# A change to a kernel

A Trainium2 kernel in Tile for eight cores. Each change is traced through the code before it is run; then its result is given, and at the end why.

## The inputs

From the reference program:

~~~python
D_MODEL = 1024
BATCH = 1
SEQ = 128
DEPTH = 2
DEC_BATCH = 1
DEC_SEQ = 1024
PAST_LEN = 256
GRID_W = 64
N_EVEN = (DEPTH + 1) // 2
N_ODD = DEPTH // 2
A_WIDTH = D_MODEL // 2
HEAD_DIM = 64
N_HEADS_A = A_WIDTH // HEAD_DIM
WIN_H_MAX = 8
WIN_W = 16
B_WIDTH = D_MODEL - A_WIDTH
POOL_WINDOWS = (2, 4, 8, 16)
N_POOL = len(POOL_WINDOWS)
POOL_GROUP = B_WIDTH // N_POOL
C_WIDTH = D_MODEL
CONV_K = 31
D_FF = 2816
FFN_CONV_K = 3
N_MOD = 6
Q_BLOCK = 128
EPS = 1e-6
NEG_INF = -1e30
kernel_name = "hybrid_natten_pool_conformer_dit_step"
_drawn_inputs = setup_float32
def setup_float32(seed: int = 0) -> dict:
    key = jax.random.key(0)
    ks = jax.random.split(key, 32)
    f32 = jnp.float32
    def nrm(k, shape, s):
        return jax.random.normal(k, shape, f32) * s
    def gain(k, shape):
        return 1.0 + 0.02 * jax.random.normal(k, shape, f32)
    D = D_MODEL
    return {
        "x_prompt": nrm(ks[0], (BATCH, SEQ, D), 1.0),
        "x_sample": nrm(ks[1], (DEC_BATCH, DEC_SEQ, D), 1.0),
        "cache_k": nrm(ks[2], (DEC_BATCH, N_EVEN, PAST_LEN, N_HEADS_A, HEAD_DIM), 1.0),
        "cache_v": nrm(ks[3], (DEC_BATCH, N_EVEN, PAST_LEN, N_HEADS_A, HEAD_DIM), 1.0),
        "c": nrm(ks[4], (DEC_BATCH, D), 1.0),
        "c_ctx": nrm(ks[5], (D,), 1.0),
        "norm_mix": gain(ks[6], (DEPTH, D)),
        "norm_ffn": gain(ks[7], (DEPTH, D)),
        "w_mod": nrm(ks[8], (DEPTH, D, N_MOD * D), 0.5 * D ** -0.5),
        "b_mod": nrm(ks[9], (DEPTH, N_MOD * D), 0.02),
        "w_in_ab": nrm(ks[10], (N_EVEN, D, 3 * A_WIDTH + B_WIDTH), D ** -0.5),
        "q_gain": gain(ks[11], (N_EVEN, HEAD_DIM)),
        "k_gain": gain(ks[12], (N_EVEN, HEAD_DIM)),
        "rpb": nrm(ks[13], (N_EVEN, N_HEADS_A, 2 * WIN_H_MAX - 1, 2 * WIN_W - 1), 0.1),
        "pool_w": nrm(ks[14], (N_EVEN, N_POOL, POOL_GROUP, POOL_GROUP), POOL_GROUP ** -0.5),
        "pool_scale": gain(ks[15], (N_EVEN, B_WIDTH)),
        "w_out_ab": nrm(ks[16], (N_EVEN, A_WIDTH + B_WIDTH, D), (A_WIDTH + B_WIDTH) ** -0.5),
        "conv_pw1": nrm(ks[17], (N_ODD, D, 2 * C_WIDTH), D ** -0.5),
        "conv_dw": nrm(ks[18], (N_ODD, CONV_K, C_WIDTH), CONV_K ** -0.5),
        "conv_dw_b": nrm(ks[19], (N_ODD, C_WIDTH), 0.02),
        "conv_ln_g": gain(ks[20], (N_ODD, C_WIDTH)),
        "conv_ln_b": nrm(ks[21], (N_ODD, C_WIDTH), 0.02),
        "conv_pw2": nrm(ks[22], (N_ODD, C_WIDTH, D), C_WIDTH ** -0.5),
        "ffn_w_in": nrm(ks[23], (DEPTH, D, 2 * D_FF), D ** -0.5),
        "ffn_conv_w": nrm(ks[24], (DEPTH, FFN_CONV_K, 2 * D_FF), FFN_CONV_K ** -0.5),
        "ffn_conv_b": nrm(ks[25], (DEPTH, 2 * D_FF), 0.02),
        "ffn_w_out": nrm(ks[26], (DEPTH, D_FF, D), D_FF ** -0.5),
    }
def setup_float32(seed=0):
    import zlib
    import numpy as np
    out = dict(_drawn_inputs(seed))
    spreads = {}
    factors = {'cache_k': 16.342,
     'cache_v': 14.204,
     'norm_mix': 2.806,
     'norm_ffn': 6.423,
     'q_gain': 8.0,
     'k_gain': 9.862,
     'rpb': 64.0,
     'pool_scale': 8.0,
     'conv_dw_b': 24.15,
     'conv_ln_g': 200.0,
     'conv_ln_b': 191.179,
     'ffn_conv_b': 7.008}
    for name, (base, spread) in spreads.items():
        noise = np.random.default_rng([zlib.crc32(name.encode()), seed]).standard_normal(out[name].shape)
        drawn = base * np.exp(spread * noise) if base else spread * noise
        out[name] = __import__('jax').numpy.asarray(drawn.astype(out[name].dtype))
    for name, factor in factors.items():
        out[name] = (out[name] * factor).astype(out[name].dtype)
    return out
def setup_inputs():
    return {k: jnp.asarray(v).astype(jnp.bfloat16) for k, v in setup_float32(0).items()}
~~~

## The kernel

This version passes the check below. Parts that the changes do not touch are left out, as marked.

~~~python
import contextlib
import ml_dtypes
import numpy as np
from concourse import bass, mybir
from concourse.expressions import smax, smin
BF = mybir.dt.bfloat16
F32 = mybir.dt.float32
A = mybir.AluOpType
AF = mybir.ActivationFunctionType
ET = mybir.EngineType
G = [list(range(8))]
EPS = 1e-6
NEG = -1e30
W = 148
WI = 146
SEGS = ((0, 0, 130), (1, 130, 148))
EDGES = (0, 129, 130, 147)
ALL = ("core_a", "core_b", "hbm")
LNEXP = "natural_log_exp_and_others"
ARS = "abs_reciprocal_sqrt_and_small"
SILU = "silu_and_others"
def input_shard_spec():
    return {
        "cache_k": (None, None, None, ALL, None),
        "cache_v": (None, None, None, ALL, None),
        "rpb": (None, ALL, None, None),
        "c": (None, ALL),
        "c_ctx": (ALL,),
        "w_mod": (None, ALL, None),
    }
def band_tables():
    tab = np.zeros((4, 128, 6, 128), np.float32)
    def window(n, w):
        m = np.zeros((n, n), np.float64)
        for t in range(n):
            lo = min(max(t - w // 2, 0), n - 1)
            hi = min(max(t - w // 2 + w - 1, 0), n - 1)
            m[lo : hi + 1, t] = 1.0 / (hi - lo + 1)
            m[t, t] -= 1.0
        return m
    for g, w in enumerate((2, 4, 8, 16)):
        full = window(512, w)
        tab[g, :, 0] = full[0:128, 128:256]
        tab[g, :, 1] = full[128:256, 128:256]
        tab[g, :, 2] = full[256:384, 128:256]
        tab[g, :, 3] = full[0:128, 0:128]
        tab[g, :, 4] = full[384:512, 384:512]
        tab[g, :, 5] = window(128, w)
    return tab.astype(ml_dtypes.bfloat16)
def select_tables():
    sel = np.zeros((8, 128, 2, W), np.float32)
    for p in range(8):
        s = min(max(128 * p - 1, 0), 894)
        for j in range(130):
            c = s + j - 128 * p + 1
            if 0 <= c <= 129:
                sel[p, j % 128, j // 128, c] = 1.0
        t = min(max(16 * p - 1, 0), 110)
        for j in range(18):
            c = t + j - 16 * p + 1
            if 0 <= c <= 17:
                sel[p, 2 + j, 1, 130 + c] = 1.0
    return sel.astype(ml_dtypes.bfloat16)
def const_blob():
    col = np.arange(64)
    cs = np.clip(col - 8, 0, 48)
    ok = (col[None, :] >= cs[:, None]) & (col[None, :] < cs[:, None] + 16)
    vneg = np.where(ok, 0.0, NEG)
    flip = np.zeros((128, 128))
    flip[0:64] = np.tile(np.eye(64)[::-1], (1, 2))
    parts = [
        np.eye(128),
        np.kron(np.eye(2), np.ones((64, 64))),
        np.concatenate([vneg, vneg], 0),
        flip,
        np.tile(np.eye(32), (4, 1)),
    ]
    return np.concatenate(parts, 1).astype(ml_dtypes.bfloat16)
def kernel(tc, ins, outs):
    nc = tc.nc
    edge_np = np.ones((8, 4), np.float32)
    edge_np[0, 0] = edge_np[0, 2] = 0.0
    edge_np[7, 1] = edge_np[7, 3] = 0.0
    em_np = np.zeros((8, W), np.float32)
    for i, c in enumerate(EDGES):
        em_np[:, c] = (1.0 - edge_np[:, i]) * 1e19
    c_blob = nc.inline_tensor(const_blob(), name="c_blob")
    c_edge = nc.inline_tensor(edge_np, name="c_edge")
    c_em = nc.inline_tensor(em_np.astype(ml_dtypes.bfloat16), name="c_em")
    c_band = nc.inline_tensor(np.ascontiguousarray(np.repeat(band_tables(), 2, 0)), name="c_band")
    c_sel = nc.inline_tensor(select_tables(), name="c_sel")
    rpbs = nc.dram_tensor("rpb_pad", [15, 128], BF)
    def dep(inst, name, sync=True):
        cls = mybir.DependencyClass.Sync if sync else mybir.DependencyClass.NoSync
        tc.add_manual_dep(inst, name, mybir.DependencyInfo(cls, mybir.DependencyReason.DATA), reason="order")
    with contextlib.ExitStack() as es:
        P1 = es.enter_context(tc.sbuf_pool(name="persist", bufs=1))
        RING = es.enter_context(tc.sbuf_pool(name="ring", bufs=21))
        early = es.enter_context(contextlib.ExitStack())
        WK = early.enter_context(tc.sbuf_pool(name="work", bufs=3))
        psum = {}
        def psum_phase(name, **bufs):
            if "es" in psum:
                psum["es"].close()
            psum["es"] = contextlib.ExitStack()
            pool = psum["es"].enter_context(tc.psum_pool(name=name, bufs=8, reuse_waits="tile"))
            psum["pool"] = pool
            psum["bufs"] = bufs
        def mm(shape, dt=F32, tag="mm"):
            return psum["pool"].tile(shape, dt, tag=tag, name=tag, bufs=psum["bufs"][tag])
        def P(shape, dt, name, tag=None):
            return P1.tile(shape, dt, name=name, tag=tag or name)
        es.enter_context(tc.manual_schedule(engines={ET.PE}))
        ordered = es.enter_context(contextlib.ExitStack())
        ordered.enter_context(tc.manual_schedule(engines={ET.Activation, ET.DVE}))
        psum_phase("psA", mm=8)
        wq = []
        gates = []
        smalls = []
        def wload(srcs):
            t = RING.tile([128, 8, 256], BF, tag="w", name="w")
            for dst, src in srcs(t):
# ... lines 123 to 127 left out
                gates.clear()
                wq.append(last.ins.name)
            for _ in range(min(2, len(smalls))):
                smalls.pop(0)()
            return t
        def kchunk(src2d, c0, k0=0, nk=8):
            def f(t):
                cols = slice(c0, c0 + 256) if isinstance(c0, int) else bass.ds(c0, 256)
                v = src2d[k0 * 128 : (k0 + nk) * 128, cols].rearrange("(k p) n -> p k n", p=128)
                yield t[:, 0:4, :], v[:, 0:4, :]
                yield t[:, 4:nk, :], v[:, 4:nk, :]
            return wload(f)
        def mchunk(l, c0, parts=2):
            def f(t):
                v, n = t[:].rearrange("p k n -> p (k n)"), 2048 // parts
                for i in range(parts):
                    yield v[:, i * n : i * n + n], ins["w_mod"][l, :, c0 + i * n : c0 + i * n + n]
            return wload(f)
        rows = {}
        def rowset(name, n):
            t = P([n, 128], BF, "row_" + name)
            state = [0]
            def add(eng, key, ap2d):
                m = ap2d.shape[0]
                eng.dma_start(out=t[state[0] : state[0] + m, :], in_=ap2d)
                rows[key] = (name, state[0])
                state[0] += m
            return t, add
        def kp(ap):
            return ap.rearrange("l (k p) -> (l k) p", p=128)
# ... lines 158 to 172 left out
        def table(name, *after):
            i = nc.scalar.preload_act_table_set(name)
            for a in after:
                dep(i.ins, a.ins.name, sync=False)
            return i
# ... lines 178 to 209 left out
        for l in range(2):
            fct.append((P([128, 128], BF, f"fcr0_{l}"), P([48, 128], BF, f"fcr1_{l}")))
        def load(out, in_):
            smalls.append(lambda: nc.sync.dma_start(out=out, in_=in_))
        def row(add, key, ap):
            smalls.append(lambda: add(nc.sync, key, ap))
        nc.sync.dma_start(out=rpbs[:], in_=rp[:])
        for nm in ("q_gain", "k_gain"):
# ... lines 218 to 235 left out
        def warm(n, cols=512):
            p = mm([128, 512], tag="mm" if "mm" in psum["bufs"] else "op")
            for _ in range(n):
                nc.tensor.matmul(p[:, 0:cols], ones128, ones[:, 0:cols], start=True, stop=True)
        warm(8)
        pars = {}
        def transpose_rows(name, t):
            n = t.shape[0]
            p = mm([128, n], BF, tag="mm" if "mm" in psum["bufs"] else "tp")
            nc.tensor.transpose(p[:], t[:], ident[0:n, 0:n])
            par = P([128, n], F32, "par_" + name)
            nc.vector.tensor_copy(par[:], p[:])
            pars[name] = par
        def pcol(key, i=0, n=1):
            name, r = rows[key]
            return pars[name][:, r + i : r + i + n]
# ... lines 252 to 263 left out
        def modmm(ps, i0, t, n=16):
            for m in range(n):
                nc.tensor.matmul(
                    ps[:, i0 + m, :],
                    t[:, m // 2, (m % 2) * 128 : (m % 2) * 128 + 128],
                    sc[:],
                    start=True,
                    stop=True,
                )
        def modsum(dst, every, bias, between=lambda: None):
            n = dst.shape[1]
            nc.vector.tensor_reduce(
                out=dst.rearrange("p j t -> p (j t)"),
                in_=every[:].rearrange("p r j t -> p (j t) r"),
                axis=mybir.AxisListType.X,
                op=A.add,
            )
            between()
            nc.vector.tensor_tensor(out=dst, in0=dst, in1=bias.unsqueeze(2).broadcast_to([128, n, 2]), op=A.add)
        def coll(dst, src, **kw):
            with tc.collective(replica_groups=G, shared_outs=[dst], sems=1) as cc:
                inc = cc.remote_dma_broadcast_einops(dst, src, remote_sem=cc.sems[0], **kw)
                cc.wait_inc(cc.sems[0], inc, acquire=[dst])
        def gather(dst, src, pat):
            coll(dst[:], src[:], repeat=pat)
        def a2a(dst, src):
            coll(dst[:], src[:], rearrange="R p S f -> S p R f")
        mod = [P([128, 48, 2], F32, "mod0"), P([128, 48, 2], F32, "mod1")]
        def winc(part):
            return [kchunk(ins["w_in_ab"][0], part * 512 + c * 256) for c in range(2)]
# ... lines 294 to 312 left out
        sqs = [WK.tile([128, 2, W], BF, tag="sq2", name="sq2", bufs=4) for _ in range(4)]
# ... lines 314 to 322 left out
        def rsq(dst, src, e=eps):
            return nc.scalar.activation(dst, src, AF.Abs_reciprocal_sqrt, bias=e[:])
# ... lines 325 to 328 left out
        def xnorm(k2, eng):
            eng.tensor_tensor(
                out=xr[:, 2 * k2 : 2 * k2 + 2, :],
                in0=x0[:, 2 * k2 : 2 * k2 + 2, :],
                in1=rs0[:].unsqueeze(1).broadcast_to([128, 2, W]),
                op=A.mult,
            )
# ... lines 336 to 339 left out
        for j0, n in ((0, 8), (8, 7)):
# ... lines 341 to 344 left out
            )
            pms.append((pm, j0, n))
        band = P([128, 6, 128], BF, "band")
        edge = P([128, 4], F32, "edge")
        emask = P([1, W], BF, "emask")
        modsum(mod[0][:, 0:16, :], every0, pcol("b_mod0", 0, 16), lambda: xnorm(1, nc.vector))
        xnorm(2, nc.vector)
        def mod_scale(l, chunk, gname, name):
            t = P([128, 8, 2], F32, name)
            g = pcol(gname, 8 * l, 8).unsqueeze(2).broadcast_to([128, 8, 2])
            nc.vector.scalar_tensor_tensor(
                out=t[:], in0=mod[l][:, 8 * chunk : 8 * chunk + 8, :], scalar=1.0, in1=g, op0=A.add, op1=A.mult
            )
            return t
# ... lines 359 to 362 left out
        def ctx_bc(t, k0):
            return t[:, k0 : k0 + 8, 1:2].broadcast_to([128, 8, 17])
# ... lines 365 to 398 left out
        kg = P([128, 1], F32, "kg")
        def proj(chunks, hs, mids=None):
            ps = [mm([128, 2, WI]) for _ in range(2)]
            n = len(hs) * 8
            for i in range(n):
                for f in (mids or {}).get(i, ()):
                    f()
                h, k = hs[i // 8], i % 8
                for p_, w in zip(ps, chunks):
                    for j in range(2):
                        nc.tensor.matmul(
# ... lines 410 to 417 left out
        def head_sq(ps):
            sq = WK.tile([128, 2, WI], BF, tag="qsq", name="qsq", bufs=4)
            nc.scalar.activation(sq[:], ps[:], AF.Square)
            return sq
        def head_scale(sq):
            s2 = mm([128, 2 * WI])
            nc.tensor.matmul(s2[:], blk, sq[:].rearrange("p j w -> p (j w)"), start=True, stop=True)
            rr = WK.tile([128, 2, WI], F32, tag="qr", name="qr", bufs=3)
            r = rr[:].rearrange("p j w -> p (j w)")
            head_scale.last = rsq(r, s2[:], eps64)
            return rr
        def slots(t, pair, e):
            return t[:, 4 * pair : 4 * pair + 4, :].rearrange("p (t e) w -> p t e w", e=2)[:, :, e, :]
        def k_out(pair, ps, rr):
            for e in range(2):
                o = 64 * e
                w = nc.vector.scalar_tensor_tensor(
                    out=slots(sndk, pair, e),
                    in0=ps[o : o + 64],
                    scalar=kg[o : o + 64],
                    in1=rr[o : o + 64],
                    op0=A.mult,
                    op1=A.mult,
                )
            return w
        qf = [WK.tile([128, 2, WI], F32, tag="qf", name="qf", bufs=2) for _ in range(2)]
        def q_scale(pair, ps, rr):
            nc.vector.scalar_tensor_tensor(out=qf[pair][:], in0=ps[:], scalar=qg[:], in1=rr[:], op0=A.mult, op1=A.mult)
        def q_hi(pair, copy):
            for e in range(2):
                o = 64 * e
                copy[e](slots(sndq, pair, e)[o : o + 64], qf[pair][o : o + 64])
        def q_lo(pair):
            for e in range(2):
                o, u = 64 * e, 64 - 64 * e
                w = nc.vector.tensor_tensor(
                    out=slots(sndq, pair, e)[u : u + 64],
                    in0=qf[pair][o : o + 64],
                    in1=slots(sndq, pair, e)[o : o + 64],
                    op=A.subtract,
                )
            return w
        def one(w, hs, mids=None):
            ps = mm([128, 2, WI])
            n = len(hs) * 8
# ... lines 463 to 481 left out
        kch = P([128, 2, 128], BF, "kch")
        nc.vector.tensor_scalar(out=qg[:], in0=pcol("q_gain"), scalar1=1.0, scalar2=None, op0=A.mult)
        nc.vector.tensor_scalar(out=kg[:], in0=pcol("k_gain"), scalar1=8.0, scalar2=None, op0=A.mult)
        def k_fin():
            krr = [head_scale(q) for q in ksq]
            for pair in range(2):
                k_out(pair, kps[pair], krr[pair])
        def q_fin(pair, ps, sq):
            q_scale(pair, ps, head_scale(sq))
            q_hi(pair, (nc.gpsimd.tensor_copy, nc.scalar.copy if pair else nc.gpsimd.tensor_copy))
            if pair:
                bias(1, 0)
                bias(1, 1)
            return q_lo(pair)
        def bias(i, e):
            pm, j0, n = pms[i]
            p = slice(64 * e, 64 * e + 64)
            nc.scalar.copy(mbig[p, j0 + e : j0 + e + n, :], pm[p, 0:n, :])
        q0 = one(winq[0], (h0, h0l), {5: [k_fin]})
        q0sq = head_sq(q0)
        bias(0, 0)
        cB = es.enter_context(contextlib.ExitStack())
        cc = cB.enter_context(
            tc.collective(
                replica_groups=G, shared_outs=[rcvq[:], rcvk[:], rcvv[:], everyb[:], kvall[:], rcv2[:]], sems=5
            )
        )
        inc = cc.remote_dma_broadcast_einops(
            rcvk[0:64], sndk[:], remote_sem=cc.sems[4], rearrange="R p S f -> S p R f"
        )
        cc.wait_inc(cc.sems[4], inc, acquire=[rcvk[0:64]])
        q1 = one(winq[1], (h0, h0l), {5: [lambda: q_fin(0, q0, q0sq)]})
        bias(0, 1)
        q1sq = head_sq(q1)
        snd_w = []
        vps = proj(winv, (h0,), {2: [lambda: snd_w.append(q_fin(1, q1, q1sq))]})
        inc = cc.remote_dma_broadcast_einops(rcvq[:], sndq[:], remote_sem=cc.sems[0], rearrange="R p S f -> S p R f")
        cc.wait_inc(cc.sems[0], inc, acquire=[rcvq[:]])
        for w in (
            nc.gpsimd.tensor_copy(mint[0:64, 0:8, :], mbig[0:64, 3:11, :]),
# ... lines 522 to 524 left out
        wmb = [mchunk(0, 2048)]
        wmb.append(mchunk(0, 4096))
        for pair, ps in enumerate(vps):
            for e in range(2):
                copy = nc.scalar.copy if e else nc.vector.tensor_copy
                copy(slots(sndv, pair, e)[64:128], ps[64 * e : 64 * e + 64])
        pps = proj(winp, (h0,))
        pts = []
        for pair, ps in enumerate(pps):
            pt = WK.tile([128, 2, WI], BF, tag="pt", name="pt", bufs=2)
            (nc.scalar.copy if pair else nc.vector.tensor_copy)(pt[:], ps[:])
            pts.append(pt)
        pdw = mm([128, 8, 32], BF)
        for m in range(8):
# ... lines 539 to 542 left out
        for t in range(2):
            nc.tensor.transpose(p[:, t, :], kc_raw[:, t].rearrange("p e d -> p (e d)"), ident)
        nc.scalar.copy(kch[:], p[:])
        for pair, pt in enumerate(pts):
            p2 = mm([128, 2, WI])
            for j in range(2):
                nc.tensor.matmul(p2[:, j, :], poolw[:, 2 * pair + j, :], pt[:, j, :], start=True, stop=True)
            for j in range(2):
                t = 2 * pair + j
                for e in range(2):
# ... lines 553 to 556 left out
                    else:
                        v_w = nc.vector.tensor_scalar(out=dst, in0=src, scalar1=sc_, scalar2=None, op0=A.mult)
        table(LNEXP, v_act)
        inc = cc.remote_dma_broadcast_einops(
            rcvv[:], sndv[:], remote_sem=cc.sems[1], rearrange="R p S f -> S p R f"
        )
        cc.wait_inc(cc.sems[1], inc, acquire=[rcvv[:]])
        wm1 = [mchunk(1, 2048 * j) for j in range(3)]
        psum_phase("psB", tp=2, op=2, big=2)
        woutc = []
        def woutchunk(c0):
            def f(t):
                v = ins["w_out_ab"][0, :, c0 : c0 + 256].rearrange("(w k p) n -> w p k n", w=2, p=64)
                yield t[0:64, :, :], v[0]
                yield t[64:128, :, :], v[1]
            return wload(f)
        for c in range(4):
            woutc.append(woutchunk(c * 256))
        kdup = nc.gpsimd.tensor_copy(rcvk[64:128], rcvk[0:64])
        dep(kdup.ins, snd_w[0].ins.name, sync=False)
# ... lines 577 to 582 left out
        snd2 = P([128, 8, W], BF, "snd2", tag="snd2")
        for c0, c1 in ((0, 1), (129, 131), (147, 148)):
            nc.vector.memset(snd2[:, :, c0:c1], 0.0)
        vt = P([128, 9, 192], BF, "vt", tag="gt")
        nc.gpsimd.memset(vt[:, :, 128:192], 1.0)
        def blk_info(c):
            if c == 8:
                return None, 0, 0, 0, 128
            s0 = min(max(2 * c - 4, 0), 8) // 2
            interior = 2 <= c <= 5
            nk = 576 if interior else 512
            j0 = 0 if interior else 2 * s0 - 2 * c + 7
            return interior, s0, nk, j0, nk + 256
# ... lines 596 to 612 left out
        def rowmax(c, sp):
            nmx = WK.tile([128, 1], F32, tag="nmx", name="nmx")
            nc.vector.tensor_reduce(
                out=nmx[:], in_=sp[:, 0 : blk_info(c)[4]], axis=mybir.AxisListType.X, op=A.max, negate=True
            )
            return nmx
        def expo(c, sp, nmx):
            tot = blk_info(c)[4]
            pe = WK.tile([128, 832], BF, tag="pe", name="pe")
            nc.scalar.activation(pe[:, 0:tot], sp[:, 0:tot], AF.Exp, bias=nmx[:])
            return pe
        def pieces(c):
            interior, s0, nk, jb, tot = blk_info(c)
            if c == 8:
                return [(0, 128, vt[:, 8, 64:192])]
            out = [(i * 128, 128, vt[:, s0 + i, 64:192]) for i in range(4)]
            out += [(nk + 128 * t, 128, vcr[:, t, :]) for t in range(2)]
            if interior:
                out.append((512, 64, vt[0:64, s0 + 4, 64:192]))
            return out
        def transposes(c, pe):
            pc = pieces(c)
            n = len(pc)
            tp = mm([128, 7, 128], BF, "tp")
            for i, (o, m, _) in enumerate(pc):
                nc.tensor.transpose(tp[:, i, :], pe[:, o : o + 128], ident)
            return tp, n
        def spread(a, copy):
            tp, n = a
            pT = WK.tile([128, 7, 128], BF, tag="pT", name="pT", bufs=3)
            copy(pT[:, 0:n, :], tp[:, 0:n, :])
            return pT
        def weighted(c, pT, op):
            pc = pieces(c)
            for i, (o, m, v) in enumerate(pc):
                nc.tensor.matmul(op, v, pT[0:m, i, :], start=(i == 0), stop=(i == len(pc) - 1))
        def finish(op, dst):
            k = op.shape[1]
            ln = WK.tile([128, 2, 128], F32, tag="dln", name="dln", bufs=2)
            nc.scalar.activation(ln[64:128, 0:k], op[64:128], AF.Ln)
            den = WK.tile([64, 2, 128], F32, tag="den", name="den", bufs=2)
            nc.scalar.activation(den[:, 0:k], ln[64:128, 0:k], AF.Exp, scale=-1.0)
            o, r = op[0:64], den[:, 0:k]
            if dst.shape[-1] == 16:
                o = o.rearrange("p k (r c) -> p (k r) c", c=16)
                r = r.rearrange("p k (r c) -> p (k r) c", c=16)
            return nc.vector.tensor_tensor(out=dst, in0=o, in1=r, op=A.mult)
        def pooled(b0, b1, p):
            for b in range(b0, b1):
# ... lines 662 to 667 left out
                else:
                    terms = [(b - 1, 0), (b, 1), (b + 1, 2)]
                for i, (sb, bt) in enumerate(terms):
                    nc.tensor.matmul(
                        p[:, b - b0, :], vt[:, sb, 0:64], band[:, bt, :], start=(i == 0), stop=(i == len(terms) - 1)
                    )
        def values(c0, c1, copy):
            p = mm([128, 4, 128], BF, "tp")
            for b in range(c0, c1):
                src = rcvv[:, b, 0:128] if b < 8 else vp[:].rearrange("p r c -> p (r c)")
                nc.tensor.transpose(p[:, b - c0, :], src, ident)
            copy(vt[:, c0:c1, 0:128], p[:, 0 : c1 - c0, :])
        wp = P([128, 8, 4, 8], F32, "wp")
        dep(nc.gpsimd.memset(wp[:], 0.0).ins, vp_w.ins.name, sync=False)
# ... lines 682 to 689 left out
        def diag(m):
            return nc.gpsimd.tensor_tensor(
                out=dg[:, m],
                in0=i4.unsqueeze(1).broadcast_to([128, 32, 32]),
                in1=wp[:, m].rearrange("p g i -> p (g i)").unsqueeze(2).broadcast_to([128, 32, 32]),
                op=A.mult,
            )
# ... lines 697 to 708 left out
        for i in range(9):
# ... lines 710 to 713 left out
            if i + 1 < 9:
                pe_[i + 1] = expo(i + 1, sp[i + 1], nm[i + 1])
            pT[i] = spread(tp, nc.scalar.copy if i in (1, 4, 7) else nc.vector.tensor_copy)
            if i == 0:
                values(0, 4, nc.vector.tensor_copy)
            if i == 1:
                values(4, 8, nc.scalar.copy)
            if i == 1:
                modmm(psb, 16, wmb[1])
# ... lines 723 to 727 left out
            for c in (i - 1,) if i < 8 else (7, 8):
# ... lines 729 to 739 left out
                if i == 8 and c == 7:
                    pp.append(mm([64, 5, 128], tag="big"))
                    pooled(4, 9, pp[1])
                    nc.scalar.copy(snd2[64:128, :, 131:147], pp[1][:, 4, :].rearrange("p (r c) -> p r c", c=16))
            if i == 5:
                values(8, 9, nc.scalar.copy)
                p = mm([128, 64], BF, "tp")
                nc.tensor.transpose(p[:], kc[:].rearrange("p r c -> p (r c)"), ident[0:64, 0:64])
                nc.scalar.copy(kvo[:, 0:64], p[:])
                nc.scalar.copy(kvo[:, 64:128], vt[:, 8, 64:128])
                inc = cc.remote_dma_broadcast_einops(
                    everyb[:], mineb[:], remote_sem=cc.sems[2], repeat="R p j t -> S p R j t"
                )
                inc += cc.remote_dma_broadcast_einops(
                    kvall[:], kvo[:], remote_sem=cc.sems[2], repeat="R p f -> S p R f"
                )
                cc.wait_inc(cc.sems[2], inc, acquire=[everyb[:], kvall[:]])
        nc.vector.tensor_copy(snd2[64:128, 4:8, 1:129], pp[1][:, 0:4, :])
        table(ARS)
        ordered.close()
        early.close()
        WK = es.enter_context(tc.sbuf_pool(name="work2", bufs=1))
        def halos(t):
            w = [
                nc.vector.tensor_copy(t[:, 1:8, 130:131], t[:, 0:7, 146:147]),
                nc.vector.tensor_copy(t[:, 0:7, 147:148], t[:, 1:8, 131:132]),
                nc.vector.tensor_copy(t[:, 0:7, 129:130], t[:, 1:8, 1:2]),
                nc.vector.tensor_copy(t[:, 1:8, 0:1], t[:, 0:7, 128:129]),
            ]
            gates.extend(i.ins.name for i in w)
        pre0 = [kchunk(ins["ffn_w_in"][0], c + 256 * j) for j in range(3) for c in (0, 2816)]
        assert not smalls
        halos(snd2)
        inc = cc.remote_dma_broadcast_einops(rcv2[:], snd2[:], remote_sem=cc.sems[3], rearrange="R p S f -> S p R f")
        cc.wait_inc(cc.sems[3], inc, acquire=[rcv2[:]])
        cB.close()
        trig = cc.last_trigger.ins.name
# ... lines 777 to 781 left out
        mineb1 = P([128, 48, 2], F32, "mineb1")
        nc.scalar.copy(mineb1[:], psb1[:])
        transpose_rows("c", rowc)
        fcw = []
        for l in range(2):
# ... lines 787 to 789 left out
            nc.tensor.transpose(p0[:, 128:176], fct[l][1][:], ident[0:48, 0:48])
            nc.scalar.copy(ft[:], p0[:])
            fcw.append(ft)
        em1 = P([128, 2, 2], F32, "em1")
        for side in range(2):
            i = nc.gpsimd.tensor_scalar(
                out=em1[:, side, :], in0=edge[:, side : side + 3 : 2], scalar1=-1.0, scalar2=None, op0=A.add
            )
            dep(i.ins, trig, sync=False)
        def quads(l, j):
            return fcw[l][:, 44 * j : 44 * j + 44].rearrange("p (h m) -> p m h", h=2)[:, 0:2, :]
        wsum, kedge = [], []
        for l in range(2):
# ... lines 803 to 805 left out
            nc.gpsimd.tensor_tensor(out=s_[:], in0=s_[:], in1=quads(l, 2), op=A.add)
            wsum.append(s_)
            k_ = P([128, 2, 2, 2, 2], F32, f"kedge{l}")
            for side in range(2):
                for m in range(2):
# ... lines 811 to 815 left out
                    )
            kedge.append(k_)
        warm(2)
        modsum(mod[0][:, 16:48, :], everyb, pcol("b_mod0", 16, 32))
        A0f = mod_scale(0, 4, "norm_ffn", "A0f")
        class Norm:
            def __init__(self, Asc, l, bchunk, lo, hi, masked, name):
# ... lines 823 to 825 left out
                for ty, s0, s1 in SEGS:
                    s0, s1 = max(s0, lo), min(s1, hi)
                    nc.gpsimd.tensor_copy(
                        self.Bf[:, :, s0:s1],
                        mod[l][:, 8 * bchunk : 8 * bchunk + 8, ty : ty + 1].broadcast_to([128, 8, s1 - s0]),
                    )
                if masked:
                    for i, c in enumerate(EDGES):
                        nc.gpsimd.tensor_scalar(
                            out=self.Bf[:, :, c : c + 1],
                            in0=self.Bf[:, :, c : c + 1],
                            scalar1=edge[:, i : i + 1],
                            scalar2=None,
                            op0=A.mult,
                        )
                self.ss = None
                self.sq = []
            def feed(self, x, k):
                lo, hi, n = self.lo, self.hi, self.n
                if self.ss is None:
                    self.xA = P([128, 8, W + 2], BF, "xA_" + self.name, tag="xA")
                    nc.gpsimd.tensor_copy(
# ... lines 848 to 852 left out
                sq = WK.tile([128, W], BF, tag="sqn", name="sqn", bufs=4)
                nc.scalar.activation(sq[:, 0:n], x[:, k, lo:hi], AF.Square, scale=1.0 / 32)
                for ty, s0, s1 in SEGS:
                    s0, s1 = max(s0, lo), min(s1, hi)
                    dst, src, a = self.xA[:, k, s0:s1], x[:, k, s0:s1], self.A[:, k, ty : ty + 1]
                    if k < 7 and ty == (k + 1) % 2:
                        nc.scalar.activation(dst, src, AF.Identity, scale=a)
                    else:
                        e = nc.vector if k >= 6 else nc.gpsimd
                        e.tensor_scalar(out=dst, in0=src, scalar1=a, scalar2=None, op0=A.mult)
                self.sq.append((k, sq))
            def stat(self, keep):
                while len(self.sq) > keep:
                    k, sq = self.sq.pop(0)
                    nc.tensor.matmul(
                        self.ss[:, 0 : self.n], ones128, sq[:, 0 : self.n],
                        start=(k == 0 and not self.masked), stop=(k == 7),
                    )
            def first(self, tiles, keep):
                n = self.n
                self.tiles = [mm([128, n + 2]) for _ in tiles]
                for k in range(8):
                    if k in keep:
                        self.stat(keep[k])
                    for ps, (w, c) in zip(self.tiles, tiles):
                        nc.tensor.matmul(
                            ps[:], w[:, k, c : c + 128], self.xA[:, k, self.lo : self.hi + 2],
                            start=(k == 0), stop=(k == 7),
                        )
            def finish(self):
# ... lines 883 to 886 left out
                wb = P([128, 4, 2], F32, "wb_" + self.name, tag="wb")
                for i, ps in enumerate(self.tiles):
                    nc.scalar.copy(wb[:, i, :], ps[:, n : n + 2])
                self.wb = wb
                if self.masked:
                    w4 = wb[:].rearrange("p (m h) s -> p m h s", h=2)
                    self.cb4 = P([128, 2, 2, 2], F32, "cb4_" + self.name, tag="cb4")
                    def bias():
                        nc.vector.tensor_tensor(
                            out=self.cb4[:], in0=w4, in1=wsum[self.l][:].unsqueeze(3).broadcast_to([128, 2, 2, 2]),
                            op=A.mult,
                        )
                        nc.vector.tensor_tensor(
                            out=self.cb4[:], in0=self.cb4[:],
                            in1=quads(self.l, 3).unsqueeze(3).broadcast_to([128, 2, 2, 2]), op=A.add,
                        )
# ... lines 903 to 923 left out
        def residual(dst, x, ps, m, l, chunk, plo, phi):
            for ty, s0, s1 in SEGS:
                s0, s1 = max(s0, plo), min(s1, phi)
                w = nc.vector.scalar_tensor_tensor(
                    out=dst[:, m, s0:s1],
                    in0=ps[:, s0 - plo : s1 - plo],
                    scalar=mod[l][:, 8 * chunk + m, ty : ty + 1],
                    in1=x[:, m, s0:s1],
                    op0=A.mult,
                    op1=A.add,
                )
            return w
        def group_mm(tiles, h, lo, hi, outer):
            ps = [mm([128, hi - lo]) for _ in tiles]
            order = [(k, i) for k in range(8) for i in range(len(tiles))]
            if not outer:
                order = [(k, i) for i in range(len(tiles)) for k in range(8)]
            for k, i in order:
                w, c = tiles[i]
                nc.tensor.matmul(ps[i][:], w[:, k, c : c + 128], h[:, k, lo:hi], start=(k == 0), stop=(k == 7))
            return ps
        Gs = P([128, 8, 212], BF, "Gs", tag="snd1")
        dep(nc.gpsimd.memset(Gs[:, :, 208:212], 0.0).ins, trig, sync=False)
        GR = ((0, 3), (3, 6), (6, 8))
        sx_, hx = [], []
        def halo_tiles(i, tag):
            m0, m1 = GR[i]
            n = (m1 - m0) * 48 + (32 if i == 0 else 0)
            sx_.append(P([128, n], BF, f"sx{i}"))
            hx.append(P([128, 10, n], BF, f"hx{i}", tag=tag))
            return nc.gpsimd.memset(hx[i][:, 0:10:9, :], 0.0)
        dep(halo_tiles(0, "rcv1").ins, trig, sync=False)
# ... lines 956 to 962 left out
        def quad(wa, wg):
            return [(wa, 0), (wg, 0), (wa, 128), (wg, 128)]
        def ffn(l, h, name, n_, pre, late=None):
            pre = list(pre)
            fw = fcw[l]
            table(SILU, n_.last)
# ... lines 969 to 976 left out
            def gate_tile(mt, pa, pg):
                cv = []
                for half, ps in ((0, pa), (1, pg)):
                    ch = half * 22 + mt
                    t = WK.tile([128, WI], BF, tag=f"cv{half}", name="cv", bufs=6)
# ... lines 982 to 995 left out
                    if half and mt % 2 == 0:
                        u = WK.tile([128, WI], BF, tag="u", name="u", bufs=3)
# ... lines 998 to 1003 left out
                    if mt < 2:
                        for side, cols in ((0, slice(0, 131, 130)), (1, slice(127, 146, 18))):
                            nc.gpsimd.tensor_tensor(
                                out=t[:, cols], in0=t[:, cols], in1=ce4[:, side, mt, half, :], op=A.add
                            )
                    cv.append(t)
                sl = WK.tile([128, WI], BF, tag="sl", name="sl", bufs=5)
                i = nc.scalar.activation(sl[:], cv[0][:], AF.Silu)
# ... lines 1012 to 1014 left out
            for j in range(11):
                wa = pre.pop(0) if pre else kchunk(ins["ffn_w_in"][l], j * 256)
                wg = pre.pop(0) if pre else kchunk(ins["ffn_w_in"][l], 2816 + j * 256)
                if j == 0:
                    ps = n_.ts
                    gate_tile(0, ps[:, 0], ps[:, 1])
                else:
                    p4 = group_mm(quad(wa, wg), h, 0, W, True) if j == 1 else None
                    for sub in range(2):
                        ps = (
# ... lines 1025 to 1032 left out
            for mc in range(4):
                ws = [kchunk(ins["ffn_w_out"][l], mc * 256, kb, min(8, 22 - kb)) for kb in (0, 8, 16)]
                def part(sub, ps, ks, mid=None):
                    for k in ks:
                        if k == 11 and mid:
                            mid()
                        nc.tensor.matmul(
                            ps[:],
                            ws[k // 8][:, k % 8, sub * 128 : sub * 128 + 128],
                            gt[:, k, :],
                            start=(k == 0),
                            stop=(k == 21),
                        )
# ... lines 1046 to 1052 left out
                else:
                    for sub in range(2):
                        m = 2 * mc + sub
                        part(sub, pp2[sub], range(22), (lambda: late(m)) if late else None)
                        yield m, pp2[sub]
        n_f0.first(quad(*pre0[0:2]), {2: 1, 4: 0})
        h = n_f0.finish()
        Bg = WK.tile([128, 8, 4, 206], BF, name="Bg", tag="Bg")
# ... lines 1061 to 1064 left out
        cc = cC.enter_context(
            tc.collective(replica_groups=G, shared_outs=[every1[:]] + [x[:] for x in hx], sems=4)
        )
        inc = cc.remote_dma_broadcast_einops(
            every1[:], mineb1[:], remote_sem=cc.sems[0], repeat="R p j t -> S p R j t"
        )
        cc.wait_inc(cc.sems[0], inc, acquire=[every1[:]])
        modsum(mod[1][:], every1, pcol("b_mod1", 0, 48))
        A1m = mod_scale(1, 1, "norm_mix", "A1m")
# ... lines 1074 to 1086 left out
        for c in range(4):
            wa1.append(kchunk(ins["conv_pw1"][0], c * 256))
            wg1.append(kchunk(ins["conv_pw1"][0], 1024 + c * 256))
        n_m1.first(quad(wa1[0], wg1[0]), {2: 1, 4: 0})
        h1 = n_m1.finish()
        table(SILU, n_m1.last)
        hb_t = P([128, 2, 2], F32, "hb")
        def first_glu(m, pa, pg):
# ... lines 1095 to 1097 left out
            th = WK.tile([128, WI], F32, tag="th", name="th", bufs=2)
            for ty, d0, s0, n in ((0, 16, 0, 128), (1, 176, 130, 16)):
# ... lines 1100 to 1103 left out
                nc.vector.tensor_scalar(
                    out=pa[:, v], in0=pa[:, v], scalar1=wb[:, 2 * m, ty : ty + 1], scalar2=None, op0=A.add
                )
                nc.vector.scalar_tensor_tensor(
                    out=Gs[:, m, d0 : d0 + n], in0=th[:, v], scalar=1.0, in1=pa[:, v], op0=A.add, op1=A.mult
                )
        def glu(m, pa, pg):
            th = WK.tile([128, WI], F32, tag="th", name="th", bufs=2)
            t = nc.scalar.activation(th[:], pg[:, 0:WI], AF.Tanh, scale=0.5)
            for d0, s0, n in ((16, 0, 128), (176, 130, 16)):
                w = nc.vector.scalar_tensor_tensor(
                    out=Gs[:, m, d0 : d0 + n], in0=th[:, s0 : s0 + n], scalar=1.0, in1=pa[:, s0 : s0 + n],
                    op0=A.add, op1=A.mult,
                )
            return t, w
        def send(i):
            m0, m1 = GR[i]
            v = sx_[i][:, 0 : (m1 - m0) * 48].rearrange("p (m t e) -> p m t e", t=3, e=16)
            for j, c in enumerate((16, 128, 176)):
                w = nc.vector.tensor_copy(v[:, :, j, :], Gs[:, m0:m1, c : c + 16])
            inc = cc.remote_dma_broadcast_einops(
                hx[i][:, 1:9, :], sx_[i][:], remote_sem=cc.sems[1 + i], repeat="R p f -> S p R f"
            )
            return inc, w
        def receive(i, inc):
            cc.wait_inc(cc.sems[1 + i], inc, acquire=[hx[i][:]])
            m0, m1 = GR[i]
            for off, js, c, st in ((0, slice(1, 3), 0, 160), (2, slice(0, 3, 2), 144, 48)):
                v = hx[i][:, bass.ds(vpid + off, 1), 0 : (m1 - m0) * 48]
                v = v.rearrange("p o (m t e) -> p (o m) t e", t=3, e=16)
                d = Gs[:, m0:m1, c : c + 16]
                dst = bass.AP(d.tensor, d.offset, [d.ap[0], d.ap[1], [st, 2], [1, 16]])
                nc.vector.tensor_copy(dst, v[:, :, js, :])
        dve, act, pool = nc.vector.tensor_copy, nc.scalar.copy, nc.gpsimd.tensor_copy
        todo = [[(j // 4, j % 4) for j in range(16)] for _ in GR]
        def shifts(i, pat):
            m0, m1 = GR[i]
            for ch in pat:
                g, t = todo[i].pop(0)
                q = (g + t) % 4
                e = {"d": dve, "a": act, "p": pool}[ch]
                e(Bg[32 * q : 32 * q + 32, m0:m1, g, :], Gs[32 * g : 32 * g + 32, m0:m1, t : t + 206])
        ordered2 = es.enter_context(contextlib.ExitStack())
        ordered2.enter_context(tc.manual_schedule(engines={ET.Activation, ET.DVE, ET.Pool}))
        p4 = group_mm(quad(wa1[1], wg1[1]), h1, 1, 147, True)
        ps = n_m1.ts
# ... lines 1150 to 1152 left out
        def pw1(m):
            o = (m % 2) * 128
            ps = (
                p4[2 * m - 4 : 2 * m - 2]
                if m < 4
                else group_mm([(wa1[m // 2], o), (wg1[m // 2], o)], h1, 1, 147, False)
            )
            return glu(m, ps[0], ps[1])
        pw1(2)
        inc0, w = send(0)
        gates.append(w.ins.name)
        wp2.append(kchunk(ins["conv_pw2"][0], 512))
        pw1(3)
        pw1(4)
# ... lines 1167 to 1172 left out
        inc2, w = send(2)
        gates.append(w.ins.name)
        wp2.append(kchunk(ins["conv_pw2"][0], 768))
        pre1 = [kchunk(ins["ffn_w_in"][1], c + 256 * j) for j in range(3) for c in (0, 2816)]
        shifts(0, "apddadpdddadd")
# ... lines 1178 to 1188 left out
        def lnsum(m):
            for d, x in ((mu, xcv), (ssq, sq8)):
                nc.tensor.matmul(
                    d, ones128, x[:, m, :], start=(m == 0 and d is mu), stop=(m == 7), skip_group_check=True
                )
        xe = hx[0][:, :, 144:176].rearrange("p r (m e) -> p r m e", e=4)
        pool(x2[:, :, 0:131:130], xe[:, bass.ds(gpid, 1), :, 2:4].rearrange("p o m e -> p (o m) e"))
        pool(x2[:, :, 129:148:18], xe[:, bass.ds(gpid + 2, 1), :, 0:2].rearrange("p o m e -> p (o m) e"))
        n_f1 = Norm(A1f, 1, 3, 0, W, True, "f1")
        for m in range(8):
            ps = mm([128, 178])
            for i in range(8):
                for g in range(4):
                    nc.tensor.matmul(
                        ps[32 * g : 32 * g + 32, :],
                        dg[:, m, 8 * g + i, :],
                        Bg[:, m, g, 4 * i : 4 * i + 178],
                        start=(i == 0),
                        stop=(i == 7),
                        tile_position=(0, 32 * g),
                    )
            b = pcol("dw_b", m)
            for c0, c1, o in ((0, 130, 0), (130, 148, 30)):
                if m in (4, 5, 7):
                    nc.vector.tensor_scalar(
                        out=xcv[:, m, c0:c1], in0=ps[:, c0 + o : c1 + o], scalar1=b, scalar2=None, op0=A.add
                    )
                else:
                    nc.scalar.activation(xcv[:, m, c0:c1], ps[:, c0 + o : c1 + o], AF.Identity, bias=b)
            nc.scalar.activation(sq8[:, m, :], xcv[:, m, :], AF.Square, scale=1.0 / 32)
            if m == 6:
                lnsum(0)
                lnsum(1)
                lnsum(2)
        for m in range(3, 7):
            lnsum(m)
        warm(1)
        lnsum(7)
        warm(10)
        mus = P([128, W], F32, "mus")
        nc.vector.tensor_scalar(out=mus[:], in0=mu, scalar1=1.0 / 1024, scalar2=None, op0=A.mult)
        msq = P([128, W], F32, "msq")
        nc.scalar.activation(msq[:], mu, AF.Square, scale=1.0 / 1024)
        rv = P([128, W], F32, "rv")
        nc.vector.tensor_tensor(out=rv[:], in0=ssq, in1=msq[:], op=A.subtract)
        nc.vector.tensor_scalar(out=rv[:], in0=rv[:], scalar1=0.0, scalar2=None, op0=A.max)
        last = rsq(rv[:], rv[:])
        table(SILU, last)
        cen = WK.tile([128, 8, W], F32, name="cen", tag="Bg")
        cb_ = P([128, 8, W], BF, "cenb", tag="snd1")
        hc = P([128, 8, W], BF, "hc", tag="h")
        def center(k2):
            kk2 = slice(2 * k2, 2 * k2 + 2)
            e = nc.gpsimd if k2 >= 2 else nc.vector
            e.tensor_tensor(
                out=cen[:, kk2, :],
                in0=xcv[:, kk2, :],
                in1=mus[:].unsqueeze(1).broadcast_to([128, 2, W]),
                op=A.subtract,
            )
        def normed(k2):
            for k in (2 * k2, 2 * k2 + 1):
                nc.vector.scalar_tensor_tensor(
                    out=cb_[:, k, :], in0=cen[:, k, :], scalar=pcol("ln_g", k), in1=rv[:], op0=A.mult, op1=A.mult
                )
        for k2 in (0, 2, 3):
            center(k2)
        for k2 in range(4):
            normed(k2)
            if k2 == 0:
                center(1)
            for k in (2 * k2, 2 * k2 + 1):
                last = nc.scalar.activation(hc[:, k, :], cb_[:, k, :], AF.Silu, bias=pcol("ln_b", k))
        table(ARS, last)
        ordered2.close()
        x3 = P([128, 8, W], F32, "x3", tag="xb")
        for m0 in (0, 4):
            tiles = [(wp2[m // 2], (m % 2) * 128) for m in range(m0, m0 + 4)]
            for m, ps in zip(range(m0, m0 + 4), group_mm(tiles, hc, 0, W, m0 == 0)):
                residual(x3, x2, ps, m, 1, 2, 0, W)
                n_f1.feed(x3, m)
            n_f1.stat(4)
        n_f1.first(quad(*pre1[0:2]), {2: 2, 4: 0})
        h = n_f1.finish()
        xo = P([128, 8, W], BF, "xo", tag="rcv2")
        xoc = P([128, 8, 16], BF, "xoc")
        chunks = {1: (0, 2), 3: (2, 4), 5: (4, 6), 7: (6, 8)}
        alls, allc = {}, {}
        fours = WK.tile([32, 4, 8, 128], BF, name="allc", tag="Bg")
        for i, (m, tag) in enumerate(((1, "snd1"), (3, "rcv1"), (5, "xA"), (7, "Bf"))):
            alls[m] = P([128, 8, 256], BF, f"alls{m}", tag=tag)
            allc[m] = fours[:, i]
        cc = es.enter_context(
            tc.collective(
                replica_groups=G, shared_outs=[t[:] for t in alls.values()] + [fours[:]], sems=4
            )
        )
        emit_late = []
        def emit(m):
            c0 = max(a for a, b in chunks.values() if a <= m)
            if m == c0:
                emit.s = WK.tile([128, 256], BF, tag="fin_s", name="fin_s", bufs=3)
            o = (m - c0) * 128
            p = mm([128, 128], BF)
            nc.tensor.transpose(p[:], xo[:, m, 1:129], ident)
            nc.scalar.copy(emit.s[:, o : o + 128], p[:])
            if m not in chunks:
                return
            n = m + 1 - c0
            p = mm([128, 128], BF)
            nc.tensor.transpose(p[0 : 16 * n, :], xoc[:, c0 : m + 1, :].rearrange("p m c -> p (m c)"), ident)
            fin_c = WK.tile([32, 128], BF, tag="fin_c", name="fin_c", bufs=3)
            nc.scalar.copy(fin_c[0 : 16 * n, :], p[0 : 16 * n, :])
            sem = cc.sems[list(chunks).index(m)]
            inc = cc.remote_dma_broadcast_einops(
                alls[m][:], emit.s[:, 0 : n * 128], remote_sem=sem, repeat="R p f -> S p R f"
            )
            inc += cc.remote_dma_broadcast_einops(
                allc[m], fin_c[0 : 16 * n, :], remote_sem=sem, repeat="R p f -> S p R f"
            )
            if emit_late:
                emit_late.pop()()
            emit_late.append(lambda: store(m, c0, n, sem, inc))
        def store(m, c0, n, sem, inc):
            cc.wait_inc(sem, inc, acquire=[alls[m][:], allc[m]])
            f0, f1 = c0 * 128, (m + 1) * 128
            nc.sync.dma_start(out=outs[1][0, :, f0:f1].rearrange("(r p) f -> p r f", p=128), in_=alls[m][:])
            for i in range(n):
                nc.sync.dma_start(
                    out=outs[0][0, :, f0 + i * 128 : f0 + i * 128 + 128].rearrange("(r c) f -> c r f", c=16),
                    in_=allc[m][16 * i : 16 * i + 16],
                )
        for i in range(2):
            w = nc.sync.dma_start(out=outs[2 + i][0, 0], in_=kvall[:, :, 64 * i : 64 * i + 64])
            dep(w.ins, n_f1.last.ins.name)
        def late(m):
            for i in (0, 1) if m == 2 else (m - 1,):
                emit(i)
        for m, ps in ffn(1, h, "f1", n_f1, pre1, late=late):
            residual(xo, x3, ps, m, 1, 5, 1, 147)
            nc.vector.tensor_copy(xoc[:, m, :], xo[:, m, 131:147])
        emit(7)
        emit_late.pop()()
        psum["es"].close()
~~~

## The check

Each version is built for the chip and then run in the instruction-level simulator with its race detector on. The run must end, and the outputs must be finite and agree with the reference within bounds. A version can fail by a data race, a semaphore race, a deadlock, NaN or inf, wrong values, a read of memory that it has not written, or a refusal by the build. The simulator fills memory that was never written with NaN and refuses most reads of bytes that still belong to an earlier tile. Tile gives a tile its slot at its first write; tiles of one tag take their slots in the order in which the code first writes them, while other ready work may be reordered; a deadlock over slots is found when the kernel is built.

## Change 1, to the kernel above

~~~diff
--- before.py
+++ after.py
@@ -3,6 +3,7 @@
 import numpy as np
 from concourse import bass, mybir
 from concourse.expressions import smax, smin
+from concourse.replica_groups import get_cc_xor_peer_info
 BF = mybir.dt.bfloat16
 F32 = mybir.dt.float32
 A = mybir.AluOpType
@@ -1283,34 +1284,40 @@
                 replica_groups=G, shared_outs=[t[:] for t in alls.values()] + [fours[:]], sems=4
             )
         )
-        emit_late = []
         def emit(m):
             c0 = max(a for a, b in chunks.values() if a <= m)
-            if m == c0:
-                emit.s = WK.tile([128, 256], BF, tag="fin_s", name="fin_s", bufs=3)
             o = (m - c0) * 128
             p = mm([128, 128], BF)
             nc.tensor.transpose(p[:], xo[:, m, 1:129], ident)
-            nc.scalar.copy(emit.s[:, o : o + 128], p[:])
+            nc.scalar.copy(alls[max(m, c0 + 1)][:, 0, o : o + 128], p[:])
             if m not in chunks:
                 return
             n = m + 1 - c0
             p = mm([128, 128], BF)
             nc.tensor.transpose(p[0 : 16 * n, :], xoc[:, c0 : m + 1, :].rearrange("p m c -> p (m c)"), ident)
-            fin_c = WK.tile([32, 128], BF, tag="fin_c", name="fin_c", bufs=3)
-            nc.scalar.copy(fin_c[0 : 16 * n, :], p[0 : 16 * n, :])
-            sem = cc.sems[list(chunks).index(m)]
-            inc = cc.remote_dma_broadcast_einops(
-                alls[m][:], emit.s[:, 0 : n * 128], remote_sem=sem, repeat="R p f -> S p R f"
-            )
-            inc += cc.remote_dma_broadcast_einops(
-                allc[m], fin_c[0 : 16 * n, :], remote_sem=sem, repeat="R p f -> S p R f"
-            )
-            if emit_late:
-                emit_late.pop()()
-            emit_late.append(lambda: store(m, c0, n, sem, inc))
-        def store(m, c0, n, sem, inc):
-            cc.wait_inc(sem, inc, acquire=[alls[m][:], allc[m]])
+            nc.scalar.copy(allc[m][0 : 16 * n, 0, :], p[0 : 16 * n, :])
+        def send_out():
+            for arm in tc.SwitchCoreId([ET.Pool, ET.SP]):
+                node, r = arm.node_id_4, arm.logical % 8
+                first = arm.logical - r
+                to = get_cc_xor_peer_info(arm.logical, r, node_id_4=node) if r else None
+                total = sum(
+                    get_cc_xor_peer_info(first + q, q, node_id_4=node).peer_dma_mask.bit_count() for q in range(1, 8)
+                )
+                if to is None:
+                    cc.wait_entry_barrier(synchronizes=[alls[m][:, 1:8] for m in chunks])
+                for i, m in enumerate(chunks):
+                    if to is not None:
+                        for t in (alls[m], allc[m]):
+                            cc.remote_dma(
+                                t[:, r, :], t[:, 0, :], remote_sem=cc.sems[i],
+                                pid=to.peer_pid, routing_id=to.peer_routing_id, dma_engine_mask=to.peer_dma_mask,
+                            )
+                    else:
+                        cc.wait_inc(cc.sems[i], 2 * total, acquire=[alls[m][:, 1:8], allc[m][:, 1:8]])
+                        store(m)
+        def store(m):
+            c0, n = chunks[m][0], 2
             f0, f1 = c0 * 128, (m + 1) * 128
             nc.sync.dma_start(out=outs[1][0, :, f0:f1].rearrange("(r p) f -> p r f", p=128), in_=alls[m][:])
             for i in range(n):
@@ -1328,5 +1335,5 @@
             residual(xo, x3, ps, m, 1, 5, 1, 147)
             nc.vector.tensor_copy(xoc[:, m, :], xo[:, m, 131:147])
         emit(7)
-        emit_late.pop()()
+        send_out()
         psum["es"].close()
~~~

### Trace

1. The diff, hunk by hunk.
 - Import: `get_cc_xor_peer_info` becomes a name of the module.
 - `emit`: `emit_late`, `emit.s` (tag `fin_s`) and `fin_c` go away. The ACT copies now write `alls[..][:, 0, ..]` and `allc[m][.., 0, :]`.
 - The two `remote_dma_broadcast_einops` calls per chunk go away, and the deferred `store` with them.
 - `send_out`: new per-core arms on Pool and SP. They hold `cc.remote_dma`, `cc.wait_entry_barrier` and `cc.wait_inc(cc.sems[i], 2 * total, ...)`.
 - `store(m)`: takes `c0, n = chunks[m][0], 2`, and its wait has moved into the arm.
 - Tail: `send_out()` replaces `emit_late.pop()()`.

2. Indices of the new ACT copies. `chunks = {1: (0, 2), 3: (2, 4), 5: (4, 6), 7: (6, 8)}`.
 - m=0: the pairs with a <= 0 give c0=0, so `max(0, 1)` = 1, `alls[1]`, o=0, columns 0:128.
 - m=1: c0=0, index 1, o=128, columns 128:256. `m in chunks`, so n=2 and the context copy runs on 32 rows.
 - m=4: c0=4, index 5, o=0. m=5: index 5, o=128.
 - m=6: c0=6, index 7, o=0. m=7: index 7, o=128.
 All 256 columns of slot 0 are written for each of the four tiles. The key always exists.

3. Shapes. `alls[m]` is [128, 8, 256], so `alls[..][:, 0, o : o + 128]` is [128, 128] bf16, equal to `p`. `fours` is [32, 4, 8, 128] and `allc[m] = fours[:, i]` is [32, 8, 128], so `allc[m][0:32, 0, :]` is [32, 128], equal to `p[0:32, :]`. ScalarE reads PSUM in any dtype at element alignment (the Trainium skill, "PSUM — Partial Sum Buffer") and writes SBUF. Each operand is legal.

4. Is any live tile overwritten by the earlier local write? `alls[1]` takes tag `snd1`, whose latest earlier owners are `Gs` and `cb_`. `cb_` is last read by the Silu that writes `hc`, before `x3`. `alls[3]` takes `rcv1` from `hx[0]`, last read by the two Pool copies into `x2`. `alls[5]` takes `xA`, read by `n_f1.first`. `alls[7]` takes `Bf`, whose use lies in the Norm code, partly left out. `fours` takes `Bg` after `cen`. The first `emit` call is `late(2)`, after `n_f1.finish()` in program order. Tile gives the slot at the first write and waits for release of the previous owner. The same tiles already stood in `shared_outs` in the same place, so the slot order is unchanged. Removing `fin_s` and `fin_c` only frees space.

5. Which core sends where? `r = arm.logical % 8`, and G holds one group of ranks 0 to 7, so `first = arm.logical - r` = 0. A peer by xor with r gives r ^ r = 0.
 - Core 1: sends `t[:, 0, :]` into slot 1 of core 0.
 - Core 4: peer 4 ^ 4 = 0, slot 4.
 - Core 7: peer 7 ^ 7 = 0, slot 7.
 - Core 0: `to` is None, it sends nothing, and its own data already sits in slot 0.
 Core 0 therefore ends with slot R holding the data of rank R, the layout that `repeat="R p f -> S p R f"` gave before. Writers of different slots touch disjoint bytes.

6. Semaphore counts. For every i each sender issues two DMAs, one for `alls[m]` and one for `allc[m]`, both on `cc.sems[i]`. The wait is `2 * total`, with `total` the sum over q=1..7 of `peer_dma_mask.bit_count()` for core `first + q`, peer q. Those are the same calls each sender makes for its own `to`, so the masks agree. Does one remote DMA raise its semaphore by one per engine in its mask? "DMA: Bandwidth & Descriptors" has each participating engine post a +1 after its data. The local rule, where HWDGE fills up to 16 and SWDGE uses all 16, is not stated for masked remote DMAs, so the mask sum is consistent with the code but not proved by it. The 32-partition transfer divides among 16 or any smaller power of two.

7. Can another increment meet that wait? Each of the four sems serves one chunk, and core 0 waits once per sem for the full sum. A partial count cannot pass, since 14 DMAs must all land. Core 0 has no broadcast left, so nothing else raises these sems. Cores 1 to 7 receive no increment from a peer. No two waits share a semaphore.

8. Removed blocks and their waits. The old `cc.wait_inc(sem, inc, acquire=[alls[m][:], allc[m]])` ran on every core. The new one runs on core 0 alone and acquires slots 1:8. `store` reads `alls[m][:]` and `allc[m][16 * i : 16 * i + 16]`, slot 0 included. Who orders slot 0? The ACT copies in `emit` write it in the same tiles, so Tile tracks that read-after-write as for any tile. Slots 1:8 are ordered by the acquire.

9. Entry into the collective. Must a sender know that core 0 has freed `xA`, `Bf`, `snd1`, `rcv1` and `Bg`? The broadcasts carried that readiness without an explicit call, and `cc.remote_dma` belongs to the same `cc`. Core 0 sends nothing, so its arm calls `cc.wait_entry_barrier(...)` itself. The `synchronizes` list names only the `alls` tiles, not `allc`. Is `allc` left open? Core 0 reads its slots only after `wait_inc` with `allc[m][:, 1:8]` in `acquire`, and its one local write is to slot 0, which no peer writes. The data order closes there. How the builder treats the shorter list is not printed.

10. Deadlock. Cores 1 to 7 issue eight DMAs and wait for no data. Core 0 waits on sems 0 to 3 in the order in which each sender issues. Nothing that a sender needs comes from core 0 except readiness, which precedes its waits. There is no cycle. The emission now follows `emit(7)` on every core, so each slot 0 has been written before it is read. A sender's source `t[:, 0, :]` is never rewritten.

11. Data stored. For m=3, `c0, n` = 2, 2 and f0:f1 = 256:512; i=0 stores context rows 0:16 to columns 256:384, and i=1 rows 16:32 to 384:512. For m=7 it is 768:1024. Every column of both outputs is covered on core 0.

12. Cores 1 to 7 no longer write `outs[0]` or `outs[1]`, while `outs[2 + i]` is still stored on all eight. Is that a failure? Every core formerly stored an identical full copy and the printed code has no output shard spec. If the check reads one core's result, rank 0 holds it all. If it reads every core's copy, the unwritten DRAM gives NaN. The printed lines do not decide which.

13. Weighing. Slots, peers, counts, layout and ordering agree. The riskiest new access is core 0's DMA read of `alls[m][:]` after seven one-sided writes, closed by `cc.wait_inc(cc.sems[i], 2 * total, acquire=[alls[m][:, 1:8], allc[m][:, 1:8]])`. The residual risks are unwritten outputs on the other seven cores, which would appear as NaN, and the builder's treatment of the entry barrier. The forecast is a pass, with moderate confidence.

Verdict before the run: it passes the check (chance of passing: 62 in 100).

### Result

The version passed the check.

## Why change 1 passed

A near version read memory that it had not written, or went out of bounds:

~~~text
concourse.bass_interp.WorkerFailure: Worker process crashed during simulation: 8 (exit code 1)
Worker 8 raised RuntimeError: Attempt to read data for sbuf tensor alls1_3277 (id: 360) accessed memory that's potentially conflicting with
- Gs_1166 (line 113, id: 157)
- cenb_3055 (line 113, id: 340)
~~~

From that version to this one:

~~~diff
--- before.py
+++ after.py
@@ -1298,5 +1298,5 @@
             nc.scalar.copy(allc[m][0 : 16 * n, 0, :], p[0 : 16 * n, :])
         def send_out():
-            for arm in tc.SwitchCoreId([ET.Pool]):
+            for arm in tc.SwitchCoreId([ET.Pool, ET.SP]):
                 node, r = arm.node_id_4, arm.logical % 8
                 first = arm.logical - r
@@ -1316,4 +1316,5 @@
                     else:
                         cc.wait_inc(cc.sems[i], 2 * total, acquire=[alls[m][:, 1:8], allc[m][:, 1:8]])
+                        store(m)
         def store(m):
             c0, n = chunks[m][0], 2
@@ -1336,5 +1337,3 @@
         emit(7)
         send_out()
-        for m in chunks:
-            store(m)
         psum["es"].close()
~~~

The easiest place to break is who reads slots 1:8 of `alls[m]`. Remote DMAs fill them on rank 0 only. Each other rank runs `cc.remote_dma(t[:, r, :], t[:, 0, :], ...)`, which writes slot r of rank 0, so its own tile holds new data in slot 0 alone. `store(m)` reads the whole of `alls[m][:]`. The line that keeps this right is `store(m)` inside the `else:` arm, directly after `cc.wait_inc(cc.sems[i], 2 * total, acquire=[alls[m][:, 1:8], allc[m][:, 1:8]])`. Here `wait_inc` executes nothing by itself. It declares the count, and the store's reads of the acquired slots wait for it. `ET.SP` in the switch lets the `nc.sync` stores sit in the arm.

In the near version the loop `for m in chunks: store(m)` stood after the switch, so every rank ran it. The message reports a read of `alls1` that meets bytes of `Gs` and `cenb`, two earlier tiles of tag `snd1`. On a rank other than 0 nothing had replaced those bytes in slots 1:8. A read after the switch waits for the largest count over the arms, but the join pads the arms that announced less, so on those ranks the wait is met without any data. The message does not say which rank worker 8 is. On rank 0 the read waits for all seven remote slots, so the refusal fits only another rank. The rule, a refused read of an earlier tile's bytes, comes from the check's text and the message.

On a chip. No chip run of this version is shown, and a pass in the simulator leaves that open.

The trace in hindsight. The forecast was right. Step 5 decided it, with step 12's observation that only core 0 stores; step 12 did not see that this same placement is what avoids reading unfilled slots.

Steps 7, 8 and 10 treat `wait_inc` as a wait that runs, as in "Core 0 waits on sems 0 to 3 in the order". The call executes nothing; core 0's later accesses to each acquired slice wait, here the stores. The absence of a cycle still holds. The recounts of 14 DMAs per semaphore and eight DMAs per sender agree.

The run settles step 12's doubt, since outputs stored by one rank are accepted, and settles for the simulator step 6's mask count and step 9's shorter `synchronizes` list. Step 4 leaned on left-out lines for `Bf`, and step 9 guessed at the builder. Step 9's "The data order closes there" does not follow from its reasons: they cover core 0's reads of `allc` and its write to slot 0, but not whether core 0 has finished with the earlier tiles of tag `Bg` when a peer's write lands.

To carry over. When an all-to-all gather becomes a gather to one rank, check that every read of the gathered tile's remote slots sits in that rank's arm with the acquire, because on the other ranks those slots still hold the earlier tile of that tag.
